# A change to a kernel

A Trainium2 kernel in raw Bass. Each change is traced through the code before it is run; then its result is given, and at the end why.

## The inputs

From the reference program:

~~~python
D_MODEL = 1024
BATCH = 1
SEQ = 256
DEPTH = 2
DEC_BATCH = 8
DEC_SEQ = 4
PAST_LEN = 2048
PAGE_SIZE = 128
N_A_LAYERS = (DEPTH + 1) // 2
N_C_LAYERS = DEPTH // 2
HA_HEADS = 4
HA_DK = 128
HA_DV = 128
HA_FDIM = HA_HEADS * HA_DK
HA_WIDTH = HA_HEADS * HA_DV
SC_WIDTH = D_MODEL - HA_WIDTH
SC_KERNEL = 3
EVEN_IN = 2 * HA_FDIM + 2 * HA_WIDTH + 3 * SC_WIDTH
EVEN_SPLITS = (HA_FDIM, 2 * HA_FDIM, 2 * HA_FDIM + HA_WIDTH, 2 * HA_FDIM + 2 * HA_WIDTH,
               2 * HA_FDIM + 2 * HA_WIDTH + SC_WIDTH, 2 * HA_FDIM + 2 * HA_WIDTH + 2 * SC_WIDTH)
GLA_HEADS = 4
GLA_KEY = D_MODEL // 2
GLA_VAL = D_MODEL
GLA_DK = GLA_KEY // GLA_HEADS
GLA_DV = GLA_VAL // GLA_HEADS
GLA_RANK = 16
GLA_NORMALIZER = 16.0
ODD_IN = 2 * GLA_KEY + 2 * GLA_VAL + GLA_RANK
ODD_SPLITS = (GLA_KEY, 2 * GLA_KEY, 2 * GLA_KEY + GLA_VAL, 2 * GLA_KEY + 2 * GLA_VAL)
MEM_LEN = 256
MEM_HEADS = 4
MEM_HD = D_MODEL // MEM_HEADS
N_GROUPS = 4
EXP_PER_GROUP = 8
TOP_K = 2
D_EXPERT = 512
~~~

The reference program's inputs, by name, type and shape:

~~~text
x_prompt: float32 [1, 256, 1024]
x_sample: float32 [8, 4, 1024]
state_hgrn: float32 [1, 8, 4, 128, 128]
state_conv: float32 [1, 8, 2, 512]
state_gla: float32 [1, 8, 4, 128, 256]
cache_mem_k: float32 [2, 8, 256, 4, 256]
cache_mem_v: float32 [2, 8, 256, 4, 256]
mem_prompt: float32 [1, 256, 1024]
w_in_a: float32 [1, 1024, 3584]
lb_a: float32 [1, 512]
conv_w: float32 [1, 512, 3]
gnorm_a: float32 [1, 128]
w_out_a: float32 [1, 1024, 1024]
w_in_c: float32 [1, 1024, 3088]
w_gk2: float32 [1, 16, 512]
b_gk2: float32 [1, 512]
gnorm_c: float32 [1, 256]
w_out_c: float32 [1, 1024, 1024]
w_mq: float32 [2, 1024, 1024]
w_mk: float32 [2, 1024, 1024]
w_mv: float32 [2, 1024, 1024]
w_mo: float32 [2, 1024, 1024]
ln_g: float32 [2, 3, 1024]
ln_b: float32 [2, 3, 1024]
w_grp: float32 [2, 1024, 4]
b_grp: float32 [2, 4]
w_er: float32 [2, 4, 1024, 8]
b_er: float32 [2, 4, 8]
w_gate: float32 [2, 4, 8, 1024, 512]
w_up: float32 [2, 4, 8, 1024, 512]
w_down: float32 [2, 4, 8, 512, 1024]
~~~

## The kernel

This version passes the check below. Parts that the changes do not touch are left out, as marked.

~~~python
from contextlib import ExitStack
import concourse.bass as bass
from concourse import mybir
ALU = mybir.AluOpType
ACT = mybir.ActivationFunctionType
AX = mybir.AxisListType
F32 = mybir.dt.float32
I32 = mybir.dt.int32
P = 128
EXP_AND_LN = "natural_log_exp_and_others"
_COLS = ({"f": 512, "q": 0, "g": 1536, "v": 1024, "bg": 2048, "cg": 2560, "h": 3072},
         {"q": 0, "v": 1024, "k": 512, "g": 2048, "g1": 2560, "v1": 1536})
CONSTS = [("ones", 128), ("eye", 128), ("upper", 128), ("iota", 128), ("fold", 32), ("bands", 192), ("own", 2), ("bmask", 8),
          ("carry", 288), ("valid", 3), ("eps", 2), ("rev", 8)]
DENSE = [(l, name) for l in range(2) for name in (*_COLS[l], "mk0", "mk1", "mv0", "mv1", "out0", "out1", "mq0", "mq1", "mo0", "mo1")]
class Steps:
    def __init__(self, eng, own, base=0):
        self.eng, self.own, self.base, self.n, self.told = eng, own, base, 0, {}
    def step(self, ins):
        self.n += 1
        ins.then_inc(self.own, 1)
        self.eng.wait_ge(self.own, self.base + self.n)
    def tell(self, ins, sem, base=0):
        self.told[sem.name] = self.told.get(sem.name, 0) + 1
        ins.then_inc(sem, 1)
        self.eng.wait_ge(sem, base + self.told[sem.name])
def build(nc, I, O):
    _, SEQ, D = I["x_prompt"].shape
    DB, DS, _ = I["x_sample"].shape
    NA, _, HEADS, DK, HDV = I["state_hgrn"].shape
    NC_, GDV = I["state_gla"].shape[0], I["state_gla"].shape[4]
    DEPTH, MEM, MH, MHD = 2, I["mem_t"].shape[1] // (D // P), 4, D // 4
    GROUPS, EPG, DE = I["b_er"].shape[1], I["b_er"].shape[2], 512
    CW = I["conv_w"].shape[1]
    NE = GROUPS * EPG
    KC = D // P
    NS = DB * DS
    NT = SEQ + NS
    PT_ = SEQ // P
    ROWS = [P] * PT_ + [NS]
    TT = len(ROWS)
    ORDER = [PT_] + list(range(PT_))
    def tile_order(inst):
        return ORDER if inst % 3 else list(range(TT))
    FINAL = (2, 0, 4)
    HALF = 512
    SLOTS = 4
    CAP = 32
    GANG = P // CAP
    GANGS = NE // GANG
    RING = 8
    UNITS = 12
    SCATTERS = 2 * PT_ + 1
    ROUNDS = -(-NT // CAP)
    LEVELS = 8
    QUAD = 32
    NEAR = 6
    SL = 3
    HOMES, FRESH = 8, 6
    MT_ = MEM // P
    RANK = I["w_gk2"].shape[1]
    ALPHA = (2.0 * DEPTH) ** 0.25
    LN_EPS, RMS_EPS = 1e-5, 1e-6
    assert NA == 1 and NC_ == 1 and DEPTH == 2 and PT_ == 2 and DK == P and DS == 4 and D == 1024
    DVC = [HDV // P, GDV // P]
    def cols(t):
        return slice(t * P, t * P + ROWS[t])
    ctx = ExitStack()
    with ctx:
        sems = {}
        def S(name):
            if name not in sems:
                sems[name] = ctx.enter_context(nc.semaphore(name))
            return sems[name]
        def sb(name, shape, dt=F32):
            return ctx.enter_context(nc.sbuf_tensor(name, shape, dt))
        const = sb("const", [P, sum(n for _, n in CONSTS)])
        def given(name, *shape):
            at = sum(n for c, n in CONSTS[:[c for c, _ in CONSTS].index(name)])
            v = const[:, at:at + dict(CONSTS)[name]]
            return v.rearrange("p (a b) -> p a b", a=shape[0]) if shape else v
# ... lines 82 to 85 left out
        W = sb("W", [P, SLOTS, KC * HALF])
        MEMB = sb("MEMB", [P, 2, KC * HALF])
        X = sb("X", [P, TT, D])
        XT = sb("XT", [P, KC, NT])
        GB = sb("GB", [P, 2, D])
# ... lines 91 to 102 left out
        SCR_WORDS = nc.sbuf_bytes_remaining // 4 - 8
        scr = sb("scr", [P, SCR_WORDS])
        ps = ctx.enter_context(nc.psum_tensor("ps", [P, 8, HALF], F32))
        class Region:
            def __init__(self):
                self.at = 0
            def take(self, *shape, rows=P):
                n = 1
                for x in shape:
                    n *= x
                assert self.at + n <= SCR_WORDS, (self.at + n, SCR_WORDS)
                v = scr[0:rows, self.at:self.at + n]
                self.at += n
                if len(shape) == 2:
                    v = v.rearrange("p (a b) -> p a b", a=shape[0])
                if len(shape) == 3:
                    v = v.rearrange("p (a b c) -> p a b c", a=shape[0], b=shape[1])
                return v
        memT = MEMB[:, 0, 0:KC * MEM].rearrange("p (k m) -> p k m", k=KC)
        KTP = MEMB[:, 0, KC * MEM:].rearrange("p (k m) -> p k m", k=KC)
        VP = MEMB[:, 1, 0:MT_ * D].rearrange("p (i d) -> p i d", i=MT_)
        shared = MEMB[:, 1, MT_ * D:]
        O_AT = SCR_WORDS - KC * NT
        mixed = scr[:, O_AT:O_AT + KC * NT].rearrange("p (k t) -> p k t", k=KC)
        MIX = []
        for l in range(2):
            r, nv = Region(), DVC[l] * P
            m = dict(q=r.take(HEADS, NT), k=r.take(HEADS, NT), b=r.take(HEADS, NT),
                     g=r.take(HEADS * DVC[l], NT), v=r.take(TT, HEADS * nv),
                     qkd=r.take(2 * NT), kexp_all=r.take(DB * P),
                     o=mixed, ktok=r.take(TT, P), sq=r.take(DVC[l], NT), rs=r.take(NT),
                     s1=r.take(nv), sf=r.take(nv), dec=[r.take(DB + PT_), small[:, :, :].rearrange("p a b -> p (a b)")[:, 0:DB + PT_]],
                     s0=r.take(DB, nv), near=r.take(NEAR, QUAD), diag=r.take(QUAD), st=r.take(TT, P), kd1=r.take(NT))
            m["qd"] = m["qkd"][:, 0:NT]
            m["kexp"] = m["kexp_all"][0:NS, :].rearrange("p (b d) -> p b d", b=DB)
# ... lines 138 to 147 left out
            assert r.at <= O_AT
            MIX.append(m)
        def halves(x, lv, upto):
            v = x[:, 0:upto].rearrange("p (n two h) -> p n two h", two=2, h=(1 << lv) // 2)
            return v[:, :, 0, :], v[:, :, 1, :]
        conv_in = conv_tail.rearrange("p c n -> p (c n)")[:, 0:CW // P * 2 * DB]
        r = Region()
        KV = [*[r.take(2 * D) for _ in range(FRESH)], MEMB[:, 0, 0:2 * D], MEMB[:, 1, 2 * D:]]
        QT = r.take(KC, NT)
        PR = r.take(MH, MEM)
        assert r.at <= O_AT
        PRT = r.take(MT_, MH * P)
        QM = r.take(DB, KC, NS)
        SS = gz[:, 0:MEM]
        OA = XT
        def own_columns(ks):
            return bass.AP(QM.tensor, QM.offset + ks.start * NS, [list(QM.ap[0]), [KC * NS + DS, DB], [NS, ks.stop - ks.start], [1, DS]])
        r = Region()
        LG, OHG, GE = r.take(TT, GROUPS + NE), r.take(TT, GROUPS), r.take(TT, GROUPS)
        SEL, OH1, OH2, WE8, AS8 = (r.take(TT, EPG) for _ in range(5))
        EM, THR = r.take(TT, GROUPS, EPG), r.take((NT - 1) // CAP)
        ASG, CMB, KEY = r.take(TT, NE), r.take(TT, NE), r.take(TT, NE + GANG)
        PG, PW, PWT = r.take(TT, GANG, CAP), r.take(TT, GANG, CAP), r.take(NT)
        XG, SG, HS, HT = r.take(KC, P), r.take(DE), r.take(DE), r.take(DE // P, P)
        Y, ACC = r.take(D), r.take(TT, D)
        EXTRA = r.take(2, KC * HALF)
        F = HEADS * DK
# ... lines 175 to 189 left out
        UNIT = {u: n for n, u in enumerate(units) if u}
# ... lines 191 to 193 left out
        def ring_slot(l, r):
            name = ring_units[r]
            more = ring_units[:r].count(None)
            return W[:, UNIT[l, name] % SLOTS, :] if name else EXTRA[:, more, :] if more < 2 else MEMB[:, more - 2, :]
        def ring_weights(l, n, per):
            return ring_slot(l, n % RING).rearrange("p (j k n) -> p j k n", j=GANG, k=per)
        def wslot(l, name):
            return W[:, UNIT[l, name] % SLOTS, :].rearrange("p (k n) -> p k n", k=KC)
        def ring_order(l, n):
            return [r for r in range(RING) if l and ring_units[r] and UNIT[l - 1, ring_units[r]] % SLOTS == n % SLOTS][0] if l else n
        def loads_in(n):
            return sum(1 for m in range(n % SLOTS, n + 1, SLOTS) if units[m] and m)
        def unit_landed(eng, l, name):
            n = UNIT[l, name]
            eng.wait_ge(S(f"w_in{n % SLOTS}"), 16 * loads_in(n))
        jobs = {}
        order = []
        def plan(stage, *names):
            jobs.setdefault(stage, [])
            for name in names:
                jobs[stage].append((len(order), name))
                order.append((stage, name))
        def plan_xt(inst):
            plan(("xt", inst), *[("xt", t, h) for t in ORDER for h in range(2)])
# ... lines 218 to 239 left out
        def number(stage, name=None):
            return max(n for n, j in jobs[stage] if name is None or j[1] == name) + 1
        def part(stage, after=None, upto=None):
            lo = number(stage, after) if after else 0
            hi = number(stage, upto) if upto else number(stage)
            return [j for j in jobs[stage] if lo <= j[0] < hi]
        BETWEEN = [
# ... lines 247 to 251 left out
        def between(l, h, place):
            lo = sum(n for at, n in BETWEEN[l].items() if at < (h, place))
            return jobs["fill", l][lo:lo + BETWEEN[l].get((h, place), 0)]
        def done_in_head(l, n):
            name = units[n][1]
            if name not in [j[1][1] for j in jobs["fill", l]]:
                return -1 if name in [j[1][1] for j in jobs["in", l]] else HEADS
            return max(h for h in range(HEADS + 1) for place in range(5) for j in between(l, h, place) if j[1][1] == name)
        GATES, QUERIES, SWISH = ("f", "gk"), ("q", "gk"), ("g", "g1")
        def kv_loads(l, i):
            uses = [n % HOMES for n in range(2 * DB)]
            return l * uses.count(i % HOMES) + uses[:i + 1].count(i % HOMES)
        per_layer = dict(
            softplus=1, b_ready=HEADS, e_ready=HEADS, qd_exp=HEADS, qd_ready=HEADS, ex_ready=HEADS, ktok_ps=HEADS, ktok=HEADS, s_ps=HEADS,
            s1_ready=HEADS, o_ps=HEADS, sq_ready=HEADS, ms_ready=HEADS, root=HEADS, score_ps=TT * HEADS, near=TT * HEADS,
            kd_ready=HEADS, qk_ready=HEADS, st_ready=TT * HEADS, kexp=HEADS, ns_ps=2 * HEADS, so_ps=HEADS, so_ready=HEADS, state_half=HEADS, ss_ps=HEADS,
            rms=HEADS, state_new=HEADS, state_out=32 * HEADS, early_out=16 * HEADS, q_masked=2, ssc=DB, os_sb=1, os_ps=1, smax=1, sexp=1, sp_ready=1, spt_ps=1, spt_sb=1, psc=PT_,
            pmax=PT_, pexp=PT_, pr_ready=PT_, prt_ps=PT_, prt_sb=PT_, po_ps=PT_, oa_ready=TT, pv_done=DB,
            memk_out=16, logits=TT, final=TT, acc_base=TT, assigned=1, ranks=1, counts=1, rounds_known=1, gdiff=1, gexp=1)
        def count_at(name, l, n):
            return l * per_layer[name] + n
        LNS = 3 * DEPTH
        expert_rows = I["experts"].rearrange("l g u p n -> u p (l g) n")
        block = ctx.enter_context(nc.Block())
        @block.sync
        def _(sp):
            sp.dma_start(XT[:].rearrange("p k t -> p (k t)"), I["xt"]).then_inc(S("xt_in"), 16)
            for c in range(4):
                sp.dma_start(W[:, 0, c * KC * P:(c + 1) * KC * P], I["first"][c]).then_inc(S(f"first_in{c}"), 16)
                if c == 0:
                    sp.dma_start(const[:], I["consts"]).then_inc(S("const_in"), 16)
            def used(n):
                l, name = units[n][:2]
                if name.startswith("out") or name.startswith("mo"):
                    i = 2 * l + (name[:2] == "mo")
                    sp.wait_ge(S("mix_unit"), 2 * i + int(name[-1]) + 1)
                else:
                    stage = [s for s in (("in", l), ("fill", l), ("mq", l)) if name in [j[1][1] for j in jobs[s]]][0]
                    sp.wait_ge(S("pipe_full"), number(stage, name))
            n = 0
            rm1 = None
            for l in range(DEPTH):
                end = max(UNIT[k] for k in UNIT if k[0] == l) + 1
                start = min(UNIT[k] for k in UNIT if k[0] == l)
                s_in = (I["state_hgrn"], I["state_gla"])[l][0].rearrange("b h k v -> h k b v")
                s_out = O[("hgrn_s", "gla_s")[l]][0].rearrange("b h k v -> h k b v")
                p_out = O[("hgrn_p", "gla_p")[l]][0, 0]
                def load_dense(n):
                    sp.dma_start(W[:, n % SLOTS, :], I["dense"][DENSE.index(units[n])]).then_inc(S(f"w_in{n % SLOTS}"), 16)
                def ring_done(r):
                    sp.wait_ge(S(f"unit_done{l - 1}"), rm1 * (GANGS * UNITS) + (GANGS * UNITS - RING + r + 1))
                for n in sorted(range(start, start + SLOTS), key=lambda n: ring_order(l, n)):
                    if l:
                        ring_done(ring_order(l, n))
                    if n:
                        load_dense(n)
                    if n == start + 1 and l == 0:
                        for t in range(PT_):
                            sp.dma_start(X[:, t, :], I["x_prompt"][0, t * P:(t + 1) * P, :]).then_inc(S("x_in"), 16)
                        sp.dma_start(X[0:NS, PT_, :], I["x_sample"].rearrange("b t d -> (b t) d")).then_inc(S("x_in"), 16)
                if l:
                    ring_done(4)
                sp.dma_start(MEMB[:, 0, 0:KC * MEM], I["mem_t"]).then_inc(S("mem_in"), 16)
                if l:
                    sp.wait_ge(S("ln_done"), 9 * l)
                sp.dma_start(MIX[l]["s0"], s_in[0]).then_inc(S(f"s0_in{l}"), 16)
                early, late, s0 = slice(0, DB // 2), slice(DB // 2, DB), MIX[l]["s0"]
                n = start + SLOTS
                for h in range(HEADS):
                    while done_in_head(l, n - SLOTS) <= h:
                        used(n - SLOTS)
                        load_dense(n)
                        n += 1
                    sp.wait_ge(S("state_half"), count_at("state_half", l, h + 1))
                    sp.dma_start(s_out[h][:, early], s0[:, early]).then_inc(S("early_out"), 16)
                    sp.wait_ge(S("state_new"), count_at("state_new", l, h + 1))
                    sp.dma_start(s_out[h][:, late], s0[:, late]).then_inc(S("state_out"), 16)
                    sp.dma_start(p_out[h], MIX[l]["sf"]).then_inc(S("state_out"), 16)
                    sp.wait_ge(S("early_out"), count_at("early_out", l, 16 * (h + 1)))
                    if h + 1 < HEADS:
                        sp.dma_start(s0[:, early], s_in[h + 1][:, early]).then_inc(S(f"s0_in{l}"), 16)
                    sp.wait_ge(S("state_out"), count_at("state_out", l, 32 * (h + 1)))
                    if h + 1 < HEADS:
                        sp.dma_start(s0[:, late], s_in[h + 1][:, late]).then_inc(S(f"s0_in{l}"), 16)
                def load_unit(n, gang):
                    rows = expert_rows[n % UNITS]
                    sp.dma_start(ring_slot(l, n % RING).unsqueeze(1), rows[:, bass.ds(gang + l * GANGS, 1), :]).then_inc(S(f"ring{n % RING}_in{l}"), 16)
                for i in range(2 * DB):
                    if i == 0:
                        sp.wait_ge(S("rms"), count_at("rms", l, HEADS))
                    elif i == FRESH:
                        while n < end:
                            used(n - SLOTS)
                            load_dense(n)
                            n += 1
                        sp.wait_ge(S("pipe_full"), number(("fill", l)))
                    if i >= HOMES:
                        sp.wait_ge(S("ssc"), count_at("ssc", l, i - HOMES + 1))
                    sp.dma_start(KV[i % HOMES], I["memory"][l, i]).then_inc(S(f"kv_in{i % HOMES}"), 16)
                for r in range(RING):
                    if ring_units[r]:
                        used(UNIT[l, ring_units[r]])
                    elif not ring_units[:r].count(None):
                        sp.wait_ge(S("memk_out"), 16 * (l + 1))
                        sp.wait_ge(S("memv_out"), 16 * (l + 1))
                        sp.wait_ge(S("oa_ready"), count_at("oa_ready", l, TT))
                    load_unit(r, 0)
                sp.wait_ge(S("rounds_known"), count_at("rounds_known", l, 1))
                rm1 = sp.value_load(rounds[0:1, 0:1], min_val=0, max_val=ROUNDS - 1)
                with sp.Fori(0, rm1 * (GANGS // 2) + (GANGS // 2 - 1)) as ii:
                    for n in range(2 * UNITS):
                        sp.wait_ge(S(f"unit_done{l}"), ii * (2 * UNITS) + (n + 1))
                        load_unit(n + RING, (ii * 2 + (n + RING) // UNITS) % GANGS)
                for n in range(2 * UNITS - RING):
                    sp.wait_ge(S(f"unit_done{l}"), rm1 * (GANGS * UNITS) + ((GANGS - 2) * UNITS + n + 1))
                    load_unit(n + RING, GANGS - 2 + (n + RING) // UNITS)
            for n, t in enumerate(tile_order(LNS)):
                sp.wait_ge(S("ln_done"), 3 * (LNS - 1) + n + 1)
                dst = O["y_prompt"][0, t * P:(t + 1) * P, :] if t < PT_ else O["y_sample"].rearrange("b t d -> (b t) d")
                sp.dma_start(dst, X[0:ROWS[t], t, :]).then_inc(S("y_out"), 16)
            sp.wait_ge(S("y_out"), 16 * TT)
        @block.gpsimd
        def _(pool):
            st = Steps(pool, S("pool_step"))
            pool.dma_start(conv_in, I["conv_rows"]).then_inc(S("conv_in"), 16)
            def load(dst, src, sem):
                pool.dma_start(dst, src, allow_slow_non_contiguous=True).then_inc(S(sem), 16)
            load(convw[:], I["conv_w"][0].rearrange("(c p) j -> p c j", p=P), "small_in")
            for l in range(2):
                load(gnorm[l][:], I[("gnorm_a", "gnorm_c")[l]][0].rearrange("(c p) -> p c", p=P), "small_in")
            load(wgz[:].rearrange("p k n -> p (k n)"), I["wgz"], "small_in")
            load(wgk2[:], I["w_gk2"][0], "small_in")
            load(bgk2[:], I["b_gk2"][0].rearrange("(c p) -> p c", p=P), "small_in")
            pool.wait_ge(S("const_in"), 16)
            for l in range(DEPTH):
                m = MIX[l]
                tt = pool.tensor_tensor
                def exponents(h):
                    b, qk, kd, dec = m["b"][:, h, :], m["qk"][h % 2], m["kd"][h % 2], m["dec"][h % 2]
                    pool.wait_ge(S("b_ready"), count_at("b_ready", l, h + 1))
                    if h == 0:
                        st.step(pool.memset(m["st"], 0.0))
                    if h >= 2:
                        pool.wait_ge(S("state_new"), count_at("state_new", l, h - 1))
                    for lv in range(1, LEVELS):
                        upto, half = (NT if lv < SL else SEQ), (1 << lv) // 2
                        (bl, br), (el, er) = halves(b, lv, upto), halves(qk[:, lv - 1, :], lv, upto)
                        mid = bl[:, :, half - 1:half].to_broadcast([P, upto // (2 * half), half])
                        tt(el, mid, bl, ALU.subtract)
                        tt(er, br, mid, ALU.subtract)
                    bp = b[:, 0:SEQ].rearrange("p (t c) -> p t c", t=PT_)
                    bs = b[:, SEQ:].rearrange("p (b t) -> p b t", b=DB)
                    tt(kd[:, 0:SEQ].rearrange("p (t c) -> p t c", t=PT_), bp[:, :, P - 1:P].to_broadcast([P, PT_, P]), bp, ALU.subtract)
                    tt(kd[:, SEQ:].rearrange("p (b t) -> p b t", b=DB), bs[:, :, DS - 1:DS].to_broadcast([P, DB, DS]), bs, ALU.subtract)
                    pool.tensor_copy(dec[:, 0:PT_], bp[:, :, P - 1])
                    st.tell(pool.tensor_copy(dec[:, PT_:], bs[:, :, DS - 1]), S("e_ready"))
                exponents(0)
                for h in range(HEADS):
                    if h + 1 < HEADS:
                        exponents(h + 1)
                    pool.wait_ge(S("ktok"), count_at("ktok", l, h + 1))
                    if h:
                        pool.wait_ge(S("ns_ps"), count_at("ns_ps", l, 2 * h))
                    st.tell(tt(m["kexp"], m["ktok"][0:NS, PT_:PT_ + 1, :].to_broadcast([NS, DB, P]),
                               bmask[0:NS].unsqueeze(2).to_broadcast([NS, DB, P]), ALU.mult), S("kexp"))
                if l == 0:
                    pool.wait_ge(S("pipe_free"), number(("fill", l), "ct"))
                    pool.dma_start(O["conv_p"][0, 0], conv_tok[0:2, :]).then_inc(S("stores"), 16)
                    pool.dma_start(O["conv_s"][0].rearrange("b j w -> (b j) w"), conv_tok[2:2 + 2 * DB, :]).then_inc(S("stores"), 16)
                pool.wait_ge(S("pipe_free"), number(("fill", l), "mk1"))
                pool.dma_start(O["mem_k"][l], KTP.rearrange("p k m -> p (k m)")).then_inc(S("memk_out"), 16)
                pool.wait_ge(S("rms"), count_at("rms", l, HEADS))
                load(router_w[:].rearrange("p k e -> p (k e)"), I["router"][l], "router_in")
                load(router_b[:, 0:GROUPS], I["b_grp"][l].partition_broadcast(P), "router_in")
                load(router_b[:, GROUPS:], I["b_er"][l].rearrange("g e -> (g e)").partition_broadcast(P), "router_in")
                pool.wait_ge(S("mix_unit"), 2 * (2 * l) + 2)
                pool.memset(QM, 0.0).then_inc(S("qm_zero"), 1)
                pool.wait_ge(S("pipe_free"), number(("fill", l)))
                pool.dma_start(O["mem_v"][l, 0].rearrange("(i p) h d -> p i (h d)", p=P), VP).then_inc(S("memv_out"), 16)
                pool.wait_ge(S("memv_out"), 16 * (l + 1))
                pool.wait_ge(S("oa_ready"), count_at("oa_ready", l, TT))
                pool.memset(PWT, 0.0)
                st.tell(pool.memset(Y, 0.0), S("zeros"))
                for n, t in enumerate(ORDER):
                    pool.wait_ge(S("ln_done"), 3 * (1 + 3 * l) + n + 1)
                    st.tell(pool.tensor_scalar(ACC[0:ROWS[t], t, :], X[0:ROWS[t], t, :], ALPHA, None, ALU.mult), S("acc_base"))
            pool.wait_ge(S("memk_out"), 16 * DEPTH)
            pool.wait_ge(S("memv_out"), 16 * DEPTH)
            pool.wait_ge(S("stores"), 16 * 2)
        @block.tensor
        def _(pe):
            mm, tr = pe.matmul, pe.transpose
            def keep_warm(n, bank=0, what=None):
                for _ in range(n):
                    mm(ps[:, bank, :], ones[:], X[:, 0, 0:HALF] if what is None else what, start=True, stop=True)
            def run_jobs(stage, some=None):
                for n, (kind, name, c) in jobs[stage] if some is None else some:
# ... lines 449 to 452 left out
                    if kind == "xt":
# ... lines 454 to 457 left out
                        elif h == 0 or by_half:
                            pe.wait_ge(S("ln_done"), 3 * (stage[1] - 1) + tile_order(stage[1]).index(t) + 1)
                        for k in range(4):
                            last = tr(bank[:, k * P:k * P + ROWS[t]], X[0:ROWS[t], t, (4 * h + k) * P:(4 * h + k + 1) * P],
# ... lines 462 to 517 left out
                def prompt(j, t):
                    for k in range(KC):
                        last = mm(ps[:, 2 * t + j, :], src[:, k, cols(t)], w[j][:, k, :], start=(k == 0), stop=(k == KC - 1))
                    return last
# ... lines 522 to 540 left out
            def mixer(l):
                m, dvc = MIX[l], DVC[l]
                nv = dvc * P
                o_bank = [4, 5]
                ktok_bank = 5 - l
                for h in range(HEADS):
                    qk, kd = m["qk"][h % 2], m["kd"][h % 2]
                    def score(lv, out, left, right):
                        a, b = (m["k"][:, h, left], m["q"][:, h, right]) if lv == 0 else (qk[:, lv - 1, left], qk[:, lv - 1, right])
                        return mm(out, a, b, start=True, stop=True)
                    run_jobs(("fill", l), between(l, h, 1))
                    pe.wait_ge(S("qk_ready"), count_at("qk_ready", l, h + 1))
                    if h:
                        pe.wait_ge(S("state_new"), count_at("state_new", l, h))
                    for t in range(PT_):
                        at = lambda a, n: slice(t * P + a, t * P + a + n)
                        for lv in range(NEAR):
                            for g in range(0, P, QUAD):
# ... lines 559 to 581 left out
                    pe.wait_ge(S("qd_ready"), count_at("qd_ready", l, h + 1))
                    pe.wait_ge(S(f"s0_in{l}"), 16 + 32 * h)
                    for b in range(DB):
                        j, r = b % 4, b // 4
                        last = mm(ps[j * NS:(j + 1) * NS, 4 + l, r * nv:(r + 1) * nv], m["qd"][:, SEQ:NT], m["s0"][:, b, :], start=True, stop=True)
                    last.then_inc(S("so_ps"), 1)
                    run_jobs(("fill", l), between(l, h, 3))
# ... lines 589 to 591 left out
                    for c in range(dvc):
                        o = ps[:, o_bank[c], :]
                        vc = slice(h * nv + c * P, h * nv + (c + 1) * P)
                        mm(o[:, cols(0)], m["v"][:, 0, vc], m["st"][:, 0, :], start=True, stop=True)
                        mm(o[:, cols(1)], m["v"][:, 1, vc], m["st"][:, 1, :], start=True, stop=False)
# ... lines 597 to 604 left out
                    for b in range(DB):
                        if l and b == DB // 2:
                            keep_warm(2, 2)
                            pe.wait_ge(S("state_half"), count_at("state_half", l, h + 1))
                        last = mm(ps[:, b // per % 2, (b % per) * nv:(b % per + 1) * nv], m["kexp"][:, b, :],
                                  m["v"][0:NS, 2, h * nv:(h + 1) * nv], start=True, stop=True)
# ... lines 611 to 615 left out
                    last.then_inc(S("ss_ps"), 1)
                pe.wait_ge(S("state_new"), count_at("state_new", l, HEADS))
                keep_warm(2)
                pe.wait_ge(S("rms"), count_at("rms", l, HEADS))
            def attention(l):
                run_jobs(("mq", l))
                def sample_scores(b):
                    pe.wait_ge(S(f"kv_in{b % HOMES}"), 16 * kv_loads(l, b))
                    keys = KV[b % HOMES].rearrange("p (k m) -> p k m", k=KC)
                    for c in range(2):
                        for h in range(MH):
                            last = mm(ps[h * NS:(h + 1) * NS, 4, 0:MEM], QM[:, b, 2 * h + c, :], keys[:, 2 * h + c, :],
                                      start=(b == 0 and c == 0), stop=(b == DB - 1 and c == 1))
                    last.then_inc(S("ssc"), 1)
                def prompt_scores(t):
                    for h in range(MH):
                        for c in range(2):
                            last = mm(ps[:, (6, 2)[t] + h // 2, (h % 2) * MEM:(h % 2 + 1) * MEM], QT[:, 2 * h + c, cols(t)],
                                      KTP[:, 2 * h + c, :], start=(c == 0), stop=(c == 1))
                    last.then_inc(S("psc"), 1)
                def prompt_turn(t):
                    pe.wait_ge(S("pr_ready"), count_at("pr_ready", l, t + 1))
                    for i in range(MT_):
                        for h in range(MH):
                            last = tr(ps[:, i, h * P:(h + 1) * P], PR[:, h, i * P:(i + 1) * P], ident)
                    last.then_inc(S("prt_ps"), 1)
                def prompt_values(t):
                    pe.wait_ge(S("prt_sb"), count_at("prt_sb", l, t + 1))
                    for k in range(KC):
                        for i in range(MT_):
                            last = mm(ps[:, (6, 2)[t] + k // 4, (k % 4) * P:(k % 4 + 1) * P], VP[:, i, k * P:(k + 1) * P],
                                      PRT[:, i, (k // 2) * P:(k // 2 + 1) * P], start=(i == 0), stop=(i == MT_ - 1))
                    last.then_inc(S("po_ps"), 1)
                def sample_values(b):
                    n = DB + b
                    pe.wait_ge(S(f"kv_in{n % HOMES}"), 16 * kv_loads(l, n))
                    values = KV[n % HOMES].rearrange("p (i d) -> p i d", i=MT_)
                    for i in range(MT_):
                        for h in range(MH):
                            last = mm(ps[h * NS:(h + 1) * NS, 4, 0:MHD], QM[:, b, i * MH + h, :], values[:, i, h * MHD:(h + 1) * MHD],
                                      start=(b == 0 and i == 0), stop=(b == DB - 1 and i == MT_ - 1))
                    last.then_inc(S("pv_done"), 1)
# ... lines 658 to 675 left out
            def attended(l):
                pe.wait_ge(S("os_sb"), count_at("os_sb", l, 1))
                for c in range(2):
                    last = tr(ps[:, 5, MEM + c * P:MEM + (c + 1) * P], SS[:, c * P:(c + 1) * P], ident)
                last.then_inc(S("os_ps"), 1)
# ... lines 681 to 707 left out
                def scatter(it, part):
                    for n in part:
                        t, j = n // 2, n % 2
                        if n >= 2:
                            pe.wait_ge(S(f"acc{l}"), it * SCATTERS + (n - 1))
                        if t < PT_:
                            last = mm(ps[:, 7 - n % 2, :], PWT[:, cols(t)], Y[:, j * HALF:(j + 1) * HALF], start=True, stop=True)
                        else:
                            for q in range(4):
                                last = mm(ps[q * NS:(q + 1) * NS, 7 - n % 2, 0:D // 4], PWT[:, cols(t)],
                                          Y[:, q * (D // 4):(q + 1) * (D // 4)], start=True, stop=True)
                        last.then_inc(S(f"scat{l}"), 1)
                def pairs_of_x(t):
                    return X[0:ROWS[t], t, :].rearrange("t (u p k) -> t u p k", u=KC // 2, k=2)
                def gather(it):
                    pe.wait_ge(S(f"pg_part{l}"), it + 1)
                    for k in range(KC):
                        for t in range(TT):
                            last = mm(ps[:, k // 4, (k % 4) * P:(k % 4 + 1) * P], pairs_of_x(t)[:, k // 2, :, k % 2],
                                      PG[0:ROWS[t], t, :, :].rearrange("p j c -> p (j c)"), start=(t == 0), stop=(t == TT - 1))
                        if k == 3:
                            last.then_inc(S(f"xg_ps0{l}"), 1)
                    last.then_inc(S(f"xg_ps1{l}"), 1)
# ... lines 731 to 733 left out
                def unit(n, turn, x, banks):
                    part, r = n % UNITS, n % RING
                    w = ring_weights(l, n, 2 if part < 8 else 1)
                    ks = [2 * (part % 4), 2 * (part % 4) + 1] if part < 8 else [part - 8]
                    pe.wait_ge(S(f"ring{r}_in{l}"), turn * (16 * 2 * UNITS // RING) + 16 * (n // RING + 1))
                    for i, k in enumerate(ks):
                        for c, bank in enumerate(banks):
                            for j in range(GANG):
                                last = mm(ps[j * CAP:(j + 1) * CAP, bank, :], x[:, k, j * CAP:(j + 1) * CAP],
                                          w[:, j, i, c * HALF:(c + 1) * HALF], start=(part % 4 == 0 and i == 0),
                                          stop=(part % 4 == 3 and i == len(ks) - 1))
                    last.then_inc(S(f"unit_done{l}"), 1)
# ... lines 746 to 776 left out
                def final(t, j):
                    return ps[0:ROWS[t], FINAL[t] + j, :]
# ... lines 779 to 798 left out
            for l in range(DEPTH):
# ... lines 800 to 809 left out
                mixer(l)
                project_out(l, MIX[l]["o"], "out", 1 + 3 * l)
                by_tile = jobs["xt", 1 + 3 * l]
                run_jobs(("xt", 1 + 3 * l), by_tile[:4])
# ... lines 814 to 819 left out
        def _(act):
            st = Steps(act, S("act_step"))
            fn = act.activation
            def load_gb(inst):
                l, n = (inst - 1) // 3, (inst - 1) % 3
                if inst > 1:
                    act.wait_ge(S("ln_done"), 3 * (inst - 1))
                act.dma_start(GB[:, 0, :], I["ln_g"][l, n].partition_broadcast(P)).then_inc(S("gb_in"), 16)
                act.dma_start(GB[:, 1, :], I["ln_b"][l, n].partition_broadcast(P)).then_inc(S("gb_in"), 16)
            def empty_jobs(stage, some=None):
                for n, (kind, name, c) in jobs[stage] if some is None else some:
                    act.wait_ge(S("pipe_full"), n + 1)
                    bank = ps[:, 6 + n % 2, :]
                    l = stage[1]
                    m = MIX[l] if l < 2 else None
                    full = bank[:, 0:NT]
                    if kind == "xt":
# ... lines 837 to 872 left out
            def mixer(l):
                m, dvc = MIX[l], DVC[l]
                z, tmp = m["b"], m["tmp"]
                stage = ("in", l)
# ... lines 877 to 886 left out
                def decays(h):
                    qk, kd, dec = m["qk"][h % 2], m["kd"][h % 2], m["dec"][h % 2]
                    act.wait_ge(S("e_ready"), count_at("e_ready", l, h + 1))
                    fn(kd, kd, ACT.Exp)
                    fn(qk[:, 0:SL - 1, :], qk[:, 0:SL - 1, :], ACT.Exp)
                    fn(dec, dec, ACT.Exp)
                    st.tell(fn(qk[:, SL - 1:, 0:SEQ], qk[:, SL - 1:, 0:SEQ], ACT.Exp), S("ex_ready"))
                def query_decays(h):
                    st.tell(fn(m["qd"], m["b"][:, h, :], ACT.Exp), S("qd_exp"))
# ... lines 896 to 900 left out
                for h in range(HEADS):
# ... lines 902 to 922 left out
                    else:
                        act.wait_ge(S("state_new"), count_at("state_new", l, HEADS - 1))
                        load_gb(1 + 3 * l)
                    act.wait_ge(S("ss_ps"), count_at("ss_ps", l, h + 1))
                    st.tell(fn(m["rs"], ps[:, 2, P:P + NT], ACT.Ln, bias=eps[:, 0:1], scale=1.0 / (dvc * P)), S("ms_ready"))
                    st.tell(fn(m["rs"], m["rs"], ACT.Exp, scale=-0.5), S("root"))
            def norm(inst, tiles=range(TT)):
                if inst % 3 == 0 and tiles[0] == 0:
                    act.preload_act_table_set(EXP_AND_LN)
                for n in tiles:
                    R = ROWS[tile_order(inst)[n]]
                    act.wait_ge(S("var_ready"), 3 * (inst - 1) + n + 1)
                    st.step(fn(mv[0:R, 2:3], mv[0:R, 1:2], ACT.Ln, bias=eps[0:R, 1:2]))
                    st.tell(fn(mv[0:R, 3:4], mv[0:R, 2:3], ACT.Exp, scale=-0.5), S("std_ready"))
            def attention(l):
                if l == 0:
                    act.wait_ge(S("stores"), 32)
                act.wait_ge(S("early_out"), count_at("early_out", l, 16 * HEADS))
                act.wait_ge(S("state_out"), count_at("state_out", l, 32 * HEADS))
                load_gb(2 + 3 * l)
                empty_jobs(("mq", l))
                def prompt_exp(t):
                    act.wait_ge(S("pmax"), count_at("pmax", l, t + 1))
                    for h in range(MH):
                        ins = fn(PR[:, h, :], ps[:, (6, 2)[t] + h // 2, (h % 2) * MEM:(h % 2 + 1) * MEM], ACT.Exp,
                                 bias=small[:, 2, h:h + 1], accum_out=small[:, 3, h:h + 1])
                        if h < MH - 1:
                            st.step(ins)
                    st.tell(ins, S("pexp"))
                def prompt_turned(t):
                    act.wait_ge(S("prt_ps"), count_at("prt_ps", l, t + 1))
                    st.step(fn(PRT[:, 0, :], ps[:, 0, :], ACT.Copy))
                    st.tell(fn(PRT[:, 1, :], ps[:, 1, :], ACT.Copy), S("prt_sb"))
                def prompt_out(t):
                    act.wait_ge(S("po_ps"), count_at("po_ps", l, t + 1))
                    st.step(fn(OA[:, 0:4, cols(t)], ps[:, (6, 2)[t], :].rearrange("p (k t) -> p k t", k=4), ACT.Copy))
                    st.tell(fn(OA[:, 4:8, cols(t)], ps[:, (7, 3)[t], :].rearrange("p (k t) -> p k t", k=4), ACT.Copy), S("oa_ready"))
# ... lines 960 to 982 left out
                def move_gathered(it):
                    act.wait_ge(S(f"xg_ps0{l}"), it + 1)
                    fn(XG[:, 0:4, :].rearrange("p k c -> p (k c)"), ps[:, 0, :], ACT.Copy).then_inc(S(f"xg_a{l}"), 1)
# ... lines 986 to 1029 left out
        def _(dve):
# ... lines 1031 to 1034 left out
            def bc(ap, *shape):
                return ap.to_broadcast(list(shape))
            def conv_head(m):
                dve.memset(m["up"][:, :, 0:2], 0.0)
                dve.wait_ge(S("conv_in"), 16)
                for c in range(CW // P):
                    ins = cp(m["us"][:, c, :, 0:2], conv_in[:, c * 16:(c + 1) * 16].rearrange("p (b j) -> p b j", b=DB))
                step(ins)
                dve.wait_ge(S("small_in"), 16 * 6)
            def by_stream(x):
                return x[:, :, SEQ:].rearrange("p c (b t) -> p c b t", b=DB)
            def conv_gate(m):
                _, cg, hh = m["conv"]
                up, us, C = m["up"], m["us"], CW // P
                dve.wait_ge(S("pipe_free"), number(("fill", 0), "h"))
                step(tt(up[:, :, 2:], cg[:, :, 0:SEQ], hh[:, :, 0:SEQ], ALU.mult))
                for c in range(C):
                    ins = tt(us[:, c, :, 2:], by_stream(cg)[:, c], by_stream(hh)[:, c], ALU.mult)
                step(ins)
                cp(conv_tail[:, :, 0:2], up[:, :, SEQ:SEQ + 2])
                for c in range(C):
                    ins = cp(conv_tail[:, c, 2:].rearrange("p (b j) -> p b j", b=DB), us[:, c, :, DS:DS + 2])
                tell(ins, S("conv_u"))
            def conv_taps(m, js):
                up, us, C = m["up"], m["us"], CW // P
                outs = m["o"][:, HEADS:HEADS + C, :]
                for j in js:
                    for c in range(C):
                        w = convw[:, c, j:j + 1]
                        for y, u in ((outs[:, c, 0:SEQ], up[:, c, j:j + SEQ]), (by_stream(outs)[:, c], us[:, c, :, j:j + DS])):
                            ins = stt(y, u, w, y, ALU.mult, ALU.add) if j else ts(y, u, w, None, ALU.mult)
                    step(ins)
                if js[-1] == 2:
                    tell(tt(outs, outs, m["conv"][0], ALU.mult), S("conv_done"))
            def mixer(l):
                m, dvc = MIX[l], DVC[l]
                nv = dvc * P
                dv = nv
# ... lines 1073 to 1083 left out
                def decayed(h):
                    q, k, qk, kd = m["q"][:, h, :], m["k"][:, h, :], m["qk"][h % 2], m["kd"][h % 2]
                    dve.wait_ge(S("ex_ready"), count_at("ex_ready", l, h + 1))
                    tt(kd, kd, k, ALU.mult).then_inc(S("kd_ready"), 1)
                    for lv in range(1, LEVELS):
                        upto = NT if lv < SL else SEQ
                        (el, er), (kl, _), (_, qr) = halves(qk[:, lv - 1, :], lv, upto), halves(k, lv, upto), halves(q, lv, upto)
                        tt(el, el, kl, ALU.mult)
                        ins = tt(er, er, qr, ALU.mult)
                    tell(ins, S("qk_ready"))
# ... lines 1094 to 1099 left out
                for h in range(HEADS):
                    dec, s0 = m["dec"][h % 2], m["s0"]
                    dve.wait_ge(S("qd_exp"), count_at("qd_exp", l, h + 1))
                    tell(tt(m["qd"], m["qd"], m["q"][:, h, :], ALU.mult), S("qd_ready"))
# ... lines 1104 to 1122 left out
                    if h:
                        dve.wait_ge(S("state_out"), count_at("state_out", l, 32 * h))
                    dve.wait_ge(S("s_ps"), count_at("s_ps", l, h + 1))
                    dve.wait_ge(S("s1_ready"), count_at("s1_ready", l, h + 1))
                    step(stt(m["sf"], m["s1"], dec[:, 1:2], ps[:, 3, nv:2 * nv], ALU.mult, ALU.add))
                    dve.wait_ge(S("o_ps"), count_at("o_ps", l, h + 1))
                    new = ps[:, 0:2, :].rearrange("p a (b v) -> p (a b) v", v=nv)
                    for b in range(DB):
                        if b % 4 == 0:
                            dve.wait_ge(S("ns_ps"), count_at("ns_ps", l, 2 * h + b // 4 + 1))
                        ins = stt(s0[:, b, :], s0[:, b, :], dec[:, PT_ + b:PT_ + b + 1], new[:, b % (2 * HALF // nv), :], ALU.mult, ALU.add)
                        if b == 3:
                            ins.then_inc(S("state_half"), 1)
                    tell(ins, S("state_new"))
                    dve.wait_ge(S("root"), count_at("root", l, h + 1))
                    for c in range(dvc):
# ... lines 1139 to 1149 left out
            def norm(inst):
                dve.wait_ge(S("gb_in"), 32 * inst)
                i = 2 * ((inst - 1) // 3) + ((inst - 1) % 3)
                for n, t in enumerate(tile_order(inst)):
                    R = ROWS[t]
                    x = X[0:R, t, :]
                    total = x
                    if inst % 3 == 0:
                        dve.wait_ge(S("final"), count_at("final", (inst - 1) // 3, n + 1))
                        if t == PT_ and inst < LNS:
                            for q in range(4):
                                part_q = slice(q * (D // 4), (q + 1) * (D // 4))
                                ins = tt(x[:, part_q], ACC[0:R, t, part_q], ps[q * NS:(q + 1) * NS, FINAL[t], 0:D // 4], ALU.add)
                            step(ins)
# ... lines 1164 to 1188 left out
                    if by_half:
                        stt(x[:, 0:HALF], x[:, 0:HALF], mv[0:R, 3:4], GB[0:R, 1, 0:HALF], ALU.mult, ALU.add).then_inc(S("ln_half"), 1)
                        tell(stt(x[:, HALF:], x[:, HALF:], mv[0:R, 3:4], GB[0:R, 1, HALF:], ALU.mult, ALU.add), S("ln_done"))
                    else:
                        tell(stt(x, x, mv[0:R, 3:4], GB[0:R, 1, :], ALU.mult, ALU.add), S("ln_done"))
            def attention(l):
                for j in range(2):
                    dve.wait_ge(S("pipe_free"), number(("mq", l), f"mq{j}"))
                    if j == 0:
                        dve.wait_ge(S("qm_zero"), l + 1)
                    ks = slice(4 * j, 4 * j + 4)
                    mine = QT[:, ks, SEQ:NT].rearrange("p k (b t) -> p b k t", b=DB)
                    tell(cp(own_columns(ks), mine), S("q_masked"))
                def prompt_max(t):
                    dve.wait_ge(S("psc"), count_at("psc", l, t + 1))
                    step(red(small[:, 4, 0:MH], ps[:, (6, 2)[t]:(8, 4)[t], :].rearrange("p a (b m) -> p (a b) m", m=MEM), AX.X, ALU.max))
                    tell(ts(small[:, 2, 0:MH], small[:, 4, 0:MH], -1.0, None, ALU.mult), S("pmax"))
                def prompt_norm(t):
                    dve.wait_ge(S("pexp"), count_at("pexp", l, t + 1))
                    step(dve.reciprocal(small[:, 5, 0:MH], small[:, 3, 0:MH]))
                    tell(tt(PR, PR, bc(small[:, 5, 0:MH].unsqueeze(2), P, MH, MEM), ALU.mult), S("pr_ready"))
# ... lines 1210 to 1220 left out
                for i in range(MT_):
                    turned = ps[:, 5, i * P:(i + 1) * P].rearrange("p (h b t) -> p b h t", h=MH, b=DB)
                    ins = cp(own_columns(slice(i * MH, (i + 1) * MH)), turned)
                    if i == 0:
                        step(ins)
                tell(ins, S("spt_sb"))
            def one_hot(dst, src, mx, n):
                step(red(mx, src, AX.X, ALU.max))
                step(tt(dst, src, bc(mx.unsqueeze(2), P, TT, n), ALU.is_equal))
                step(tt(dst, dst, bc(rev[:, 0:n].unsqueeze(1), P, TT, n), ALU.mult))
                step(red(small[:, 15, 0:TT], dst, AX.X, ALU.max))
                step(tt(dst, dst, bc(small[:, 15, 0:TT].unsqueeze(2), P, TT, n), ALU.is_equal))
            def moe(l):
# ... lines 1234 to 1267 left out
                def one_hots(e):
                    tt(PG, io, bc(KEY[:, :, e].unsqueeze(3), P, TT, GANG, CAP), ALU.is_equal).then_inc(S(f"pg_part{l}"), 1)
                one_hots(slice(0, GANG))
                step(ts(KEY[:, :, NE:], KEY[:, :, 0:GANG], -float(CAP), None, ALU.add))
                step(tt(w2, w1, dif, ALU.mult))
# ... lines 1273 to 1286 left out
                def move_gathered(it):
                    dve.wait_ge(S(f"xg_ps1{l}"), it + 2)
                    cp(XG[:, 4:8, :].rearrange("p k c -> p (k c)"), ps[:, 1, :]).then_inc(S(f"xg_d{l}"), 1)
                def add_scattered(n):
                    t, j, bank = n // 2, n % 2, 7 - n % 2
                    if t < PT_:
                        a = ACC[:, t, j * HALF:(j + 1) * HALF]
                        ins = tt(a, a, ps[:, bank, :], ALU.add)
                    else:
                        for q in range(4):
                            a = ACC[0:NS, t, q * (D // 4):(q + 1) * (D // 4)]
                            ins = tt(a, a, ps[q * NS:(q + 1) * NS, bank, 0:D // 4], ALU.add)
                    ins.then_inc(S(f"acc{l}"), 1)
# ... lines 1300 to 1329 left out
_INS = ["x_prompt", "x_sample", "state_hgrn", "state_gla",
        "lb_a", "conv_w", "gnorm_a", "gnorm_c", "w_gk2", "b_gk2", "ln_g", "ln_b", "b_grp", "b_er"]
def _rows_by_partition(w):
    return w.reshape(w.shape[0] // P, P, w.shape[1]).swapaxes(0, 1)
def _constants():
# ... lines 1335 to 1337 left out
    c = {"ones": _np.ones((P, P)), "eye": _np.eye(P), "upper": n[None] > p[:, None], "iota": _np.tile(n, (P, 1))}
# ... lines 1339 to 1354 left out
    c["eps"] = _np.tile([1e-6, 1e-5], (P, 1))
    c["rev"] = _np.tile(8 - _np.arange(8), (P, 1))
# ... lines 1357 to 1376 left out
    def gangs(w, rows):
        l, g, e, r, c = w.shape
        w = w.reshape(l, g * e // 4, 4, 4, P, rows * c).transpose(0, 1, 3, 4, 2, 5)
        return w.reshape(l, g * e // 4, 4, P, 4 * rows * c)
# ... lines 1381 to 1388 left out
def kernel(**inputs):
# ... lines 1390 to 1393 left out
    arrays, I, O = {}, {}, {}
    for name, a in {**{name: inputs[name] for name in _INS}, **_laid_out(inputs)}.items():
        a = _np.ascontiguousarray(a)
        arrays[f"in_{name}"] = a
        I[name] = nc.dram_tensor(f"in_{name}", a.shape, mybir.dt.from_np(a.dtype), kind="ExternalInput").ap()
    like = {k: inputs[k].shape for k in _INS}
    depth, _, mem, mh, mhd = inputs["cache_mem_k"].shape
    outs = [
        ("y_prompt", like["x_prompt"]), ("y_sample", like["x_sample"]),
        ("hgrn_p", (like["state_hgrn"][0], 1) + tuple(like["state_hgrn"][2:])),
        ("conv_p", (inputs["state_conv"].shape[0], 1) + tuple(inputs["state_conv"].shape[2:])),
        ("gla_p", (like["state_gla"][0], 1) + tuple(like["state_gla"][2:])),
        ("mem_k", (depth, P, mh * mhd // P * mem)), ("mem_v", (depth, 1, mem, mh, mhd)),
        ("hgrn_s", like["state_hgrn"]), ("conv_s", inputs["state_conv"].shape), ("gla_s", like["state_gla"]),
    ]
    for name, shape in outs:
        O[name] = nc.dram_tensor(f"out_{name}", tuple(shape), F32, kind="ExternalOutput").ap()
# ... lines 1411 to 1417 left out
~~~

## The check

Each version is built for the chip and then run in the instruction-level simulator with its race detector on. The run must end, and the outputs must be finite and agree with the reference within bounds. A version can fail by a data race, a semaphore race, a deadlock, NaN or inf, wrong values, a read of memory that it has not written, or a refusal by the build. The simulator fills memory that was never written with NaN and refuses most reads of bytes that still belong to an earlier tile. The race detector takes semaphore waits and drains, with what follows from them, as order. Queue order serves between TensorE's matmuls and transposes, except in the row-tile case below; on another engine it does not order a compute instruction's write after an earlier compute instruction's read, whatever the distance. It also counts as data races, when nothing orders them, two engines on one PSUM bank and 32-partition quadrant, reads included; two matmuls from different row tiles of one tiling mode into one bank and quadrant; and two Pool instructions in which different Q7 cores both read or both write the same 16 partitions, the cores being counted from each operand's start partition. A wait on an engine's compute instruction covers its earlier compute instructions. Most reads of SBUF or PSUM bytes last written under another tensor's name are refused, padding included.

## Change 1, to the kernel above

~~~diff
--- before.py
+++ after.py
@@ -293,9 +293,6 @@
             for l in range(DEPTH):
                 end = max(UNIT[k] for k in UNIT if k[0] == l) + 1
                 start = min(UNIT[k] for k in UNIT if k[0] == l)
-                s_in = (I["state_hgrn"], I["state_gla"])[l][0].rearrange("b h k v -> h k b v")
-                s_out = O[("hgrn_s", "gla_s")[l]][0].rearrange("b h k v -> h k b v")
-                p_out = O[("hgrn_p", "gla_p")[l]][0, 0]
                 def load_dense(n):
                     sp.dma_start(W[:, n % SLOTS, :], I["dense"][DENSE.index(units[n])]).then_inc(S(f"w_in{n % SLOTS}"), 16)
                 def ring_done(r):
@@ -312,33 +309,20 @@
                 if l:
                     ring_done(4)
                 sp.dma_start(MEMB[:, 0, 0:KC * MEM], I["mem_t"]).then_inc(S("mem_in"), 16)
-                if l:
-                    sp.wait_ge(S("ln_done"), 9 * l)
-                sp.dma_start(MIX[l]["s0"], s_in[0]).then_inc(S(f"s0_in{l}"), 16)
-                early, late, s0 = slice(0, DB // 2), slice(DB // 2, DB), MIX[l]["s0"]
                 n = start + SLOTS
                 for h in range(HEADS):
                     while done_in_head(l, n - SLOTS) <= h:
                         used(n - SLOTS)
                         load_dense(n)
                         n += 1
-                    sp.wait_ge(S("state_half"), count_at("state_half", l, h + 1))
-                    sp.dma_start(s_out[h][:, early], s0[:, early]).then_inc(S("early_out"), 16)
-                    sp.wait_ge(S("state_new"), count_at("state_new", l, h + 1))
-                    sp.dma_start(s_out[h][:, late], s0[:, late]).then_inc(S("state_out"), 16)
-                    sp.dma_start(p_out[h], MIX[l]["sf"]).then_inc(S("state_out"), 16)
-                    sp.wait_ge(S("early_out"), count_at("early_out", l, 16 * (h + 1)))
-                    if h + 1 < HEADS:
-                        sp.dma_start(s0[:, early], s_in[h + 1][:, early]).then_inc(S(f"s0_in{l}"), 16)
-                    sp.wait_ge(S("state_out"), count_at("state_out", l, 32 * (h + 1)))
-                    if h + 1 < HEADS:
-                        sp.dma_start(s0[:, late], s_in[h + 1][:, late]).then_inc(S(f"s0_in{l}"), 16)
                 def load_unit(n, gang):
                     rows = expert_rows[n % UNITS]
                     sp.dma_start(ring_slot(l, n % RING).unsqueeze(1), rows[:, bass.ds(gang + l * GANGS, 1), :]).then_inc(S(f"ring{n % RING}_in{l}"), 16)
                 for i in range(2 * DB):
                     if i == 0:
                         sp.wait_ge(S("rms"), count_at("rms", l, HEADS))
+                        sp.wait_ge(S("early_out"), count_at("early_out", l, 16 * HEADS))
+                        sp.wait_ge(S("state_out"), count_at("state_out", l, 32 * HEADS))
                     elif i == FRESH:
                         while n < end:
                             used(n - SLOTS)
@@ -386,6 +370,13 @@
             for l in range(DEPTH):
                 m = MIX[l]
                 tt = pool.tensor_tensor
+                s_in = (I["state_hgrn"], I["state_gla"])[l][0].rearrange("b h k v -> h k b v")
+                s_out = O[("hgrn_s", "gla_s")[l]][0].rearrange("b h k v -> h k b v")
+                p_out = O[("hgrn_p", "gla_p")[l]][0, 0]
+                early, late, s0 = slice(0, DB // 2), slice(DB // 2, DB), m["s0"]
+                if l:
+                    pool.wait_ge(S("ln_done"), 9 * l)
+                pool.dma_start(s0, s_in[0]).then_inc(S(f"s0_in{l}"), 16)
                 def exponents(h):
                     b, qk, kd, dec = m["b"][:, h, :], m["qk"][h % 2], m["kd"][h % 2], m["dec"][h % 2]
                     pool.wait_ge(S("b_ready"), count_at("b_ready", l, h + 1))
@@ -414,6 +405,17 @@
                         pool.wait_ge(S("ns_ps"), count_at("ns_ps", l, 2 * h))
                     st.tell(tt(m["kexp"], m["ktok"][0:NS, PT_:PT_ + 1, :].to_broadcast([NS, DB, P]),
                                bmask[0:NS].unsqueeze(2).to_broadcast([NS, DB, P]), ALU.mult), S("kexp"))
+                    pool.wait_ge(S("state_half"), count_at("state_half", l, h + 1))
+                    pool.dma_start(s_out[h][:, early], s0[:, early]).then_inc(S("early_out"), 16)
+                    pool.wait_ge(S("state_new"), count_at("state_new", l, h + 1))
+                    pool.dma_start(s_out[h][:, late], s0[:, late]).then_inc(S("state_out"), 16)
+                    pool.dma_start(p_out[h], m["sf"]).then_inc(S("state_out"), 16)
+                    pool.wait_ge(S("early_out"), count_at("early_out", l, 16 * (h + 1)))
+                    if h + 1 < HEADS:
+                        pool.dma_start(s0[:, early], s_in[h + 1][:, early]).then_inc(S(f"s0_in{l}"), 16)
+                    pool.wait_ge(S("state_out"), count_at("state_out", l, 32 * (h + 1)))
+                    if h + 1 < HEADS:
+                        pool.dma_start(s0[:, late], s_in[h + 1][:, late]).then_inc(S(f"s0_in{l}"), 16)
                 if l == 0:
                     pool.wait_ge(S("pipe_free"), number(("fill", l), "ct"))
                     pool.dma_start(O["conv_p"][0, 0], conv_tok[0:2, :]).then_inc(S("stores"), 16)
~~~

### Trace

1. The diff in order.
 - Hunk 1 drops `s_in`, `s_out`, `p_out` from the sync queue.
 - Hunk 2 drops from sync the `ln_done` wait, the first `s0` load, and per head the waits on `state_half`, `state_new`, `early_out`, `state_out` with five DMAs.
 - Hunk 2 also adds sync waits on `early_out` and `state_out` before the first `KV` load.
 - Hunk 3 puts the names, the `ln_done` wait and the first `s0` load at the top of the Pool layer loop.
 - Hunk 4 puts the per-head stores and reloads after the `kexp` write on Pool.
 Buffers are `s0`, `sf` and the DRAM states; semaphores are `s0_in{l}`, `early_out`, `state_out`. No shape or PSUM bank changes.

2. Names and operands. `m = MIX[l]` precedes `s0 = m["s0"]`; `HEADS`, `DB` and `DK` come from `build`. A Pool DMA between SBUF and DRAM without cast or transpose is legal. Both sides are [128, b, v] with contiguous v: 512 bytes for layer 0 (`nv` 128), 1024 bytes for layer 1 (`nv` 256). The full load has 128 × 8 = 1024 runs, about 64 per engine. The conv weight load on the same queue already has 128 × 4 × 3 = 1536 runs of one element. The descriptor carveout of 16 KiB per partition over 16 partitions per ring holds 16384 descriptors of 16 bytes. Space is no concern.

3. First load, layer 0. Pool waits `const_in` 16, fed by sync without a Pool dependency, then starts the load of `s0`. Nothing printed touches that part of `scr` earlier. PE reads after `s0_in0` reaches 16 + 32·0 = 16, the full count of the one DMA.

4. First load, layer 1. The `s0` bytes alias the expert phase: `EXTRA`, `XG`, `ACC` and others. Sync formerly had both its `ring_done` waits and `ln_done` 9 before this load; Pool has only `ln_done` 9. Can an expert access still be open? The ninth `ln_done` comes from `norm(3)` on DVE, after `final` reached 3. The increment of `final` is in left-out lines, but `FINAL` banks hold its result, and the DVE wait on it precedes the norm. PE runs the units before that result, each after `ring{r}_in{l}`, so ring DMAs into `EXTRA` have landed and been read. The number of loaded units equals the number consumed: 8 initially, then `n + RING` for each done unit up to the last. `ACC` is read by DVE before `ln_done`. Pool's own `acc_base` writes were waited on by `st.tell`. The chain covers the aliases.

5. Pool queue, head 0. The order is `exponents(0)`, `exponents(1)`, `ktok` 1, `kexp`, `state_half` 1, `state_new` 1. Is `state_half` waiting for later Pool work? DVE needs `ns_ps` 1, `s_ps`, `s1_ready`, `o_ps` of head 0 and `ex_ready` of heads 0 and 1; PE needs `kexp` 1. Pool has provided `e_ready` 2 and `kexp` 1. The stores follow, then `early_out` 16 and `state_out` 32, met by DMAs already issued. The `s0` halves reload and give `s0_in` 16 + 32 = 48, which is what PE wants for h = 1.

6. Middle head. Iteration 1 begins with `exponents(2)`, which already waited on `state_new` 1, so the new wait adds no dependency except DMA completion. Iteration 2 runs `exponents(3)`, `kexp` 3, and waits `state_new` 3. Formerly Pool could go on to `ktok` 4 and `kexp` 4. Does head 2's state need those? Its new-state matmuls read `kexp` written for head 2, and `kexp` 4 itself already waited on `ns_ps` 6. Head 2 does not rest on head 3's `kexp`. In DVE, `state_out` 32·h is wanted at head h: 64 at h = 2, issued by Pool at the end of iteration 1. No cycle.

7. Last head. Pool waits `state_half` 4, `state_new` 4, `early_out` 64, `state_out` 128, then goes to the `stores` and `memk_out` DMAs. Might head 3's state wait for those? The printed waiters are ACT's `stores` 32 in `attention`, after its mixer, sync's `memk_out` among its ring loads, and Pool's own waits at its end. None lies before `state_new` 4. Parts of the fill handling are left out; a wait there on this layer's `memk_out` cannot be judged, though none is shown.

8. Data order within a head. DVE increments `state_half` at b == 3, and `early` is 0:4. The store reads those four slots only. `late` and `sf` are stored after `state_new`, which covers the earlier `sf` step. Reload of each half follows the full count of its store. PE's `so_ps` reads of `s0` precede its `ns_ps` increments, which DVE waits for before writing `s0`, so the reload is after them too. DVE rewrites `sf` after `state_out` 32·h. Does having all on the SWDGE queue weaken this? Queue order is never used; each dependent DMA is behind a semaphore wait, as the Trainium skill's DMA page demands.

9. Shared semaphores. Early and late reloads may be in flight together on `s0_in`, and the printed wait is for their sum. `state_out` gets 16 + 16 and every wait takes the full 32. All increments of these three now come from Pool, none remain on sync. Layer 1 increments of `early_out` follow `ln_done` 9, long after sync's and ACT's layer 0 waits of 64, because attention needs the `KV` loads behind sync's wait.

10. Sync without pacing. Head loads of `W` go on as soon as `used(n - SLOTS)` passes. Could one overwrite a slot in use? `used` waits `pipe_full` for the last job with that name, a PE increment after its reads. The sequence of n is the same, since `done_in_head` is static. The `w_in` count for the prior load was consumed by that same PE job, so no wait is open to a different increment. `mem_t` goes into `MEMB` behind `ring_done(4)` and never rested on the removed `ln_done` wait, which came after it.

11. `KV` loads. Slots 0 to 5 cover 12288 words of `scr`, aliasing mixer buffers, `s0` and `sf` possibly among them. `rms` 4 covers the compute uses. The removed completion waits are the ones that kept these loads after the state stores; hunk 2 restores exactly them: 64 and 128 in layer 0, 128 and 256 in layer 1. ACT has the same waits in its own `attention`. Pool's QM memset comes after its own waits too.

12. Weighing. No fault was found. The riskiest access is Pool's layer 1 write of `s0` over expert buffers, closed by `pool.wait_ge(S("ln_done"), 9 * l)`; next is sync's `KV` load over `s0`, closed by the two added waits. The residual risk is a wait in unseen fill lines or Pool's longer blocking. The forecast is that the version passes.

Verdict before the run: it passes the check (chance of passing: 88 in 100).

### Result

The version passed the check. It also gave the right result on a Trainium2 chip.

## Why change 1 passed

A near version failed with a data race:

~~~text
RaceCondition: Single-core race (core 0)
WRITE(scr) without proper synchronization with prior op READ(scr) that updates state_out to 128, but this WRITE only waited on state_out >= 96. Both are SDMA packets (numbered per (queue, engine) ring, over the whole run, in the order their producers registered them): prior is packets on SWDGE queue 0 (qPoolDynamic) engines 0,1,2,3,4,5,6,7,8,9,10,11,12,13,14,15 (#25 on engine 0); current is packets on HWDGE queue of SP (qSPDynamicHW) engines 0,1,2,3,4,5,6,7,8,9,10,11,12,13,14,15 (#27 on engine 0): different DMA queues, and nothing but a waited semaphore orders packets across queues. Remedy: wa [cut]
[cut]
~~~

From that version to this one:

~~~diff
--- before.py
+++ after.py
@@ -322,4 +322,6 @@
                     if i == 0:
                         sp.wait_ge(S("rms"), count_at("rms", l, HEADS))
+                        sp.wait_ge(S("early_out"), count_at("early_out", l, 16 * HEADS))
+                        sp.wait_ge(S("state_out"), count_at("state_out", l, 32 * HEADS))
                     elif i == FRESH:
                         while n < end:
~~~

The easiest break is in the first `KV` loads on the sync queue. They used to follow sync's own waits on the stores; those waits moved to Pool with the DMAs, and `rms` does not say that head 3's stores are done.

Counting `take` calls in layer 0, `sf` covers words 8832 to 8959 of `scr` and `s0` words 8970 to 9993. `KV[4]` covers 8192 to 10239, over both. Pool's last stores of `s0[:, late]` and `sf` may still be reading there.

`sp.wait_ge(S("early_out"), count_at("early_out", l, 16 * HEADS))` and `sp.wait_ge(S("state_out"), count_at("state_out", l, 32 * HEADS))` close this.

The near version lacks just these two. Its message names a `scr` write on the SP queue against a `scr` read on SWDGE queue 0 that brings `state_out` to 128, with only 96 waited on. 128 is 32 · 4, head 3 of layer 0. 96 is likely inherited through `rms` from DVE's head 3 wait on `32 * h`. The pair is likely one of those two stores and the load of `KV[4]`.

The rule comes from the message and agrees with the skill page on DMA: only a waited semaphore orders packets of different queues.

The trace in hindsight. The forecast was right, and step 11 decided it: it found the `KV` alias and the removed completion waits. Its "possibly among them" is certain: in layer 0 `KV[4]` covers all of `sf` and `s0`.

Step 4 is false in "`EXTRA`, `XG`, `ACC` and others". Layer 1 `s0` covers words 12202 to 14249. `XG` ends at 2736, `ACC` at 8368, and `EXTRA` runs from 8368 to 16559, so of the expert buffers only `EXTRA` is aliased. Its unit-count argument covers that; its use of `final` leans on left-out lines.

Steps 7 and 12 left open a wait in unseen fill lines or longer Pool blocking; the passing run settles that for the deadlock. Step 2 is false in "1536 runs of one element": in `"(c p) j -> p c j"` the three `j` lie next to each other in DRAM, so the conv weight load has 128 × 4 = 512 runs of three elements there. Its conclusion on space rests on the carveout figure and stands. Steps 6, 8, 9 and 10 recount correctly.

To carry over. When DMAs and their completion waits move from one queue to another, list each later load left on the old queue that overwrites the same bytes, and check that it still waits for the full count of the last store. A semaphore that marks the end of compute does not cover stores whose completion its engine did not know when it signalled.
